# A change to a kernel

A Trainium2 kernel in Tile. Each change is traced through the code before it is run; then its result is given, and at the end why.

## The inputs

From the reference program:

~~~python
D_MODEL = 2048
BATCH = 1
SEQ = 512
DEPTH = 1
CHUNK = 64
N_MIXERS = 2
N_RWKV = (DEPTH + N_MIXERS - 1) // N_MIXERS
N_MAMBA = DEPTH // N_MIXERS
RWKV_HEAD = 64
RWKV_HEADS = D_MODEL // RWKV_HEAD
LORA_DECAY = 96
LORA_ICLR = 96
LORA_VALUE = 64
LORA_GATE = 256
GN_EPS = 64e-5
SSM_INNER = 2 * D_MODEL
SSM_HEAD = 64
SSM_HEADS = SSM_INNER // SSM_HEAD
SSM_GROUPS = 8
SSM_HPG = SSM_HEADS // SSM_GROUPS
SSM_STATE = 128
SSM_CONV = 4
SSM_BC = SSM_GROUPS * SSM_STATE
SSM_CONV_DIM = SSM_INNER + 2 * SSM_BC
SSM_PROJ = SSM_INNER + SSM_CONV_DIM + SSM_HEADS
FFN_HIDDEN = 5504
FFN_CONV = 3
RMS_EPS = 1e-6
N_MOD = 6
kernel_name = "rwkv7_mamba2_convffn_sandwich_adaln_trunk"
~~~

The reference program's inputs, by name, type and shape:

~~~text
x: float32 [1, 512, 2048]
c: float32 [1, 2048]
ada_w: float32 [2048, 12288]
ada_b: float32 [12288]
ada_table: float32 [1, 12288]
norm_mix_pre: float32 [1, 2048]
norm_mix_post: float32 [1, 2048]
norm_ffn_pre: float32 [1, 2048]
norm_ffn_post: float32 [1, 2048]
rwkv_mu: float32 [1, 6, 2048]
rwkv_w_rkv: float32 [1, 3, 2048, 2048]
rwkv_w0: float32 [1, 2048]
rwkv_w1: float32 [1, 2048, 96]
rwkv_w2: float32 [1, 96, 2048]
rwkv_a0: float32 [1, 2048]
rwkv_a1: float32 [1, 2048, 96]
rwkv_a2: float32 [1, 96, 2048]
rwkv_v0: float32 [0, 2048]
rwkv_v1: float32 [0, 2048, 64]
rwkv_v2: float32 [0, 64, 2048]
rwkv_g1: float32 [1, 2048, 256]
rwkv_g2: float32 [1, 256, 2048]
rwkv_k_k: float32 [1, 2048]
rwkv_k_a: float32 [1, 2048]
rwkv_r_k: float32 [1, 32, 64]
rwkv_ln_w: float32 [1, 2048]
rwkv_ln_b: float32 [1, 2048]
rwkv_w_o: float32 [1, 2048, 2048]
ssm_w_in: float32 [0, 2048, 10304]
ssm_conv_w: float32 [0, 4, 6144]
ssm_conv_b: float32 [0, 6144]
ssm_dt_bias: float32 [0, 64]
ssm_a_log: float32 [0, 64]
ssm_d: float32 [0, 64]
ssm_norm: float32 [0, 4096]
ssm_w_out: float32 [0, 4096, 2048]
ffn_w_in: float32 [1, 2048, 11008]
ffn_conv_w: float32 [1, 3, 11008]
ffn_conv_b: float32 [1, 11008]
ffn_w_out: float32 [1, 5504, 2048]
~~~

## The kernel

This version passes the check below.

~~~python
from contextlib import ExitStack, nullcontext
import numpy as np
import concourse.bacc as bacc
import concourse.bass as bass
import concourse.tile as tile
from concourse import mybir
from concourse.bass_utils import run_bass_kernel_spmd
F32 = mybir.dt.float32
F32R = mybir.dt.float32r
AF = mybir.ActivationFunctionType
ALU = mybir.AluOpType
T = 512
P = 128
HD = 64
NC = T // HD
CH = 8
NL, NF = 4, 3
W0, N2 = 3, 1
NE = 3
HS = (slice(0, T // 2), slice(T // 2, T))
ALL = slice(0, T)
KAPPA = float(np.exp(-0.5))
RMS_EPS = 1e-6
GN_EPS = 64e-5
VEC_D = ["b0", "b1", "b2", "b3", "b4", "b5", "t0", "t1", "t2", "t3", "t4", "t5", "npre", "npost", "fpre", "fpost",
         "mu0", "mu1", "mu2", "mu3", "mu4", "mu5", "w0", "a0", "kk", "ka", "rk", "lnw", "lnb", "c"]
VI = {n: i for i, n in enumerate(VEC_D)}
class Cfg:
    def __init__(self, D, F, LW, LA, LG):
        self.D, self.F, self.LW, self.LA, self.LG = D, F, LW, LA, LG
        self.KT = D // P
        self.FT = F // P
        self.GT = LG // P
        self.units = plan(self)
        self.nchunks = -(-len(self.units) // CH)
def out_passes(kt):
    sizes = []
    while kt:
        sizes.append(min(kt, 6 if kt > 4 else 4))
        kt -= sizes[-1]
    return sizes
def first_out(kt):
    return max(1, kt - W0), 2 + N2
def out_order(ft, n):
    e = ft - min(ft, NE)
    return [(f, i) for f in range(e) for i in range(n)] + [(f, i) for i in range(n) for f in range(e, ft)]
def plan(g):
    KT, FT, GT = g.KT, g.FT, g.GT
    u = []
    nv0 = min(3, KT - 2) if KT > 2 else 0
    for kt in range(KT):
        u += [("w1", kt, 0), ("a1", kt, 0)] + [("g1", kt, j) for j in range(GT)]
        u += [("v", kt, b) for b in range(nv0)]
    for b in range(nv0, KT - 2):
        u += [("v", kt, b) for kt in range(KT)]
    u += [("v", kt, b) for kt in range(KT) for b in (KT - 2, KT - 1)]
    for b in range(KT - 2):
        u += [("k", kt, b) for kt in range(KT // 2)] + [("w2", 0, b), ("a2", 0, b)]
        u += [("k", kt, b) for kt in range(KT // 2, KT)]
    u += [(n, 0, KT - 2) for n in ("w2", "a2")]
    u += [("k", kt, b) for kt in range(KT) for b in (KT - 2, KT - 1)]
    u += [(n, 0, KT - 1) for n in ("w2", "a2")]
    for b in range(KT):
        u += [("r", kt, b) for kt in range(KT)]
        if b:
            u += [("g2", j, b - 1) for j in range(GT)]
    w0, n0 = first_out(KT)
    u += [("wo", kt, 0) for kt in range(w0)] + [("g2", j, KT - 1) for j in range(GT)]
    u += [("wo", kt, b) for b in range(1, n0) for kt in range(w0)]
    u += [("wo", kt, b) for kt in range(w0, KT) for b in range(n0)]
    for b in range(n0, KT - NL):
        u += [("wo", kt, b) for kt in range(KT)]
    for _ in range(2):
        u += [("wo", kt, b) for b in range(KT - NL, KT) for kt in range(KT)]
    for _ in range(2):
        u += [("fi", kt, q * FT + j) for kt in range(KT) for j in range(NF) for q in (0, 1)]
    for j in range(NF, FT):
        u += [("fi", kt, q * FT + j) for q in (0, 1) for kt in range(KT)]
    b0 = 0
    for n in out_passes(KT):
        for _ in range(1 if b0 + n < KT else 2):
            u += [("fo", f, b0 + i) for f, i in out_order(FT, n)]
        b0 += n
    return u
def consts():
    i = np.arange(P)
    col = {}
    parts = []
    def add(name, a):
        col[name] = (sum(p.shape[1] for p in parts), a.shape[1])
        parts.append(a.astype(np.float32))
    h, m = i // HD, i % HD
    j = np.arange(HD)
    add("id64", (m[:, None] == j[None]).astype(np.float32))
    add("bo", (h[:, None] == h[None]).astype(np.float32))
    add("cen", np.eye(P) - (h[:, None] == h[None]) / 64.0)
    strict = (j[None] < m[:, None]).astype(np.float32)
    add("m1", np.concatenate([strict, np.ones((P, HD)), strict], 1))
    incl = (m[:, None] <= j[None]).astype(np.float32)
    one = np.ones((P, HD), np.float32)
    hA = (h == 0)[:, None]
    add("m2", np.concatenate([np.where(hA, one, incl), np.where(hA, incl, one)], 1))
    add("mq0", np.concatenate([np.where(hA, one, incl), one], 1))
    add("mq1", np.concatenate([one, np.where(hA, incl, one)], 1))
    sc = np.ones((P, T), np.float32)
    sc[:, ::HD] = 0
    add("scan", sc)
    add("sel", (i % 32 == 0).astype(np.float32)[:, None])
    return np.concatenate(parts, 1), col
CONST, CCOL = consts()
def body(ctx, tc, g, ap):
    nc = tc.nc
    KT, FT, GT, D = g.KT, g.FT, g.GT, g.D
    V, S, G, PE = nc.vector, nc.scalar, nc.gpsimd, nc.tensor
    PSUM, DRAM = bass.MemoryType.PSUM, bass.MemoryType.DRAM
    cp = ctx.enter_context(tc.tile_pool(name="cp", bufs=1))
    wp = ctx.enter_context(tc.tile_pool(name="wp", bufs=1))
    pp = ctx.enter_context(tc.tile_pool(name="pp", bufs=1, space=PSUM))
    dp = ctx.enter_context(tc.tile_pool(name="dp", bufs=1, space=DRAM))
    def bank(i, shape=(P, T)):
        return pp.tile(list(shape), F32, tag=f"b{i}", name=f"bk{i}")
    def dram(name, shape):
        return dp.tile(list(shape), F32, tag=name, name=name)
    vec = cp.tile([P, len(VEC_D), KT], F32, name="vec")
    S.dma_start(vec, ap["vec"])
    fvec = cp.tile([P, 4, 2 * FT], F32, name="fvec")
    S.dma_start(fvec, ap["fvec"])
    ones = cp.tile([P, P], F32, name="ones")
    V.memset(ones, 1.0)
    def vc(name, kt):
        return vec[:, VI[name], kt:kt + 1]
    eps_r = cp.tile([P, 1], F32, name="eps_r")
    V.memset(eps_r, RMS_EPS)
    eps_g = cp.tile([P, 1], F32, name="eps_g")
    V.memset(eps_g, GN_EPS)
    bt = cp.tile([P, 6, KT], F32, name="bt")
    V.tensor_tensor(bt, vec[:, 0:6, :], vec[:, 6:12, :], ALU.add)
    oka = cp.tile([P, KT], F32, name="oka")
    V.tensor_scalar(oka, vec[:, VI["ka"], :], -1.0, 1.0, ALU.mult, ALU.add)
    csig = cp.tile([P, KT], F32, name="csig")
    S.activation(csig, vec[:, VI["c"], :], AF.Sigmoid)
    cs = cp.tile([P, KT], F32, name="cs")
    V.tensor_tensor(cs, csig, vec[:, VI["c"], :], ALU.mult)
    shm = cp.tile([P, KT], F32, name="shm")
    sm = cp.tile([P, KT], F32, name="sm")
    mods = {q: cp.tile([P, KT], F32, name=f"mod{q}") for q in (2, 3, 4, 5)}
    wst = {"load": 0, "split": 0, "use": 0, "raw": {}, "half": {}}
    def w_load():
        c = wst["load"]
        if c >= g.nchunks:
            return
        r = wp.tile([P, CH * P], F32, tag="wr", name="wr", bufs=3)
        nc.sync.dma_start(r, ap["w"][c])
        wst["raw"][c] = r
        wst["load"] = c + 1
    def w_split():
        h = wst["split"]
        c, o = h // 2, (h % 2) * (CH // 2) * P
        if c >= g.nchunks:
            return
        n = CH // 2 * P
        r = wst["raw"][c][:, o:o + n]
        hi = wp.tile([P, n], F32R, tag="wh", name="wh", bufs=4)
        lo = wp.tile([P, n], F32R, tag="wl", name="wl", bufs=4)
        S.copy(hi, r)
        V.tensor_tensor(lo, r, hi.bitcast(F32), ALU.subtract)
        wst["half"][h] = (hi, lo)
        wst["split"] = h + 1
    def unit(*key):
        i = wst["use"]
        assert g.units[i] == key, (i, g.units[i], key)
        h = i // (CH // 2)
        while wst["load"] < min(g.nchunks, h // 2 + 3):
            w_load()
        while wst["split"] <= min(2 * g.nchunks - 1, h + 2):
            w_split()
        hi, lo = wst["half"][h]
        o = (i % (CH // 2)) * P
        wst["use"] = i + 1
        return hi[:, o:o + P], lo[:, o:o + P]
    sides, fast = [], []
    nt = [0]
    def tick():
        nt[0] += 1
        for s in list(sides):
            for _ in range(2 if s in fast and nt[0] % 2 else 1):
                if next(s, "end") == "end":
                    sides.remove(s)
                    break
    def drain(*gens):
        while any(s in sides for s in gens):
            tick()
    def mm3(out, key, x, start, stop, m=P, kp=P, cs=ALL):
        wh, wl = unit(*key)
        xh, xl = x
        PE.matmul(out[:, cs], wh[0:kp, 0:m], xh[0:kp, cs], start=start, stop=False)
        PE.matmul(out[:, cs], wh[0:kp, 0:m], xl[0:kp, cs], start=False, stop=False)
        PE.matmul(out[:, cs], wl[0:kp, 0:m], xh[0:kp, cs], start=False, stop=stop)
        tick()
    def split(pool, src, tag, bufs, parts=P, tagl=None):
        hi = pool.tile([P, T], F32R, tag=tag + "h", name=tag + "h", bufs=bufs)
        lo = pool.tile([P, T], F32R, tag=tag + "l", name=tag + "l", bufs=bufs)
        S.copy(hi[0:parts], src)
        V.tensor_tensor(lo[0:parts], src, hi[0:parts].bitcast(F32), ALU.subtract)
        return hi, lo
    def rstd(pool, acc, b, name):
        ps = bank(b)
        PE.matmul(ps, ones, acc, start=True, stop=True)
        return rstd_of(pool, ps, name)
    def rstd_of(pool, ps, name):
        r = pool.tile([P, T], F32, tag=name, name=name)
        S.activation(r, ps, AF.Ln, bias=eps_r, scale=1.0 / D)
        S.activation(r, r, AF.Exp, scale=-0.5)
        return r
    def exps(after, *acts):
        with tc.issue_after(after.ins):
            last = S.preload_act_table_set("natural_log_exp_and_others")
        for a in acts:
            with tc.issue_after(last.ins):
                last = S.activation(*a[0], **a[1])
        return last
    XB = KT + 1
    xp = ctx.enter_context(tc.tile_pool(name="xp", bufs=1))
    early = ExitStack()
    kp_ = early.enter_context(tc.tile_pool(name="kcp", bufs=1))
    cst = kp_.tile([P, CONST.shape[1]], F32, name="cst")
    S.dma_start(cst, ap["cst"])
    def K(name):
        o, n = CCOL[name]
        return cst[:, o:o + n]
    lp = early.enter_context(tc.tile_pool(name="lp", bufs=1))
    d_th, d_al = dram("d_th", (P, T)), dram("d_al", (P, T))
    d_sg = [dram(f"d_sg{j}", (P, T)) for j in range(GT)]
    d_xk = [dram(f"d_xk{i}", (P, T)) for i in range(KT)]
    d_xr = [dram(f"d_xr{i}", (P, T)) for i in range(KT)]
    d_v = [dram(f"d_v{i}", (P, T)) for i in range(KT)]
    d_vt = [dram(f"d_vt{i}", (T, P)) for i in range(KT)]
    d_y = [dram(f"d_y{i}", (P, T)) for i in range(KT)]
    d_x1 = [dram(f"d_x1{i}", (P, T)) for i in range(KT)]
    hp_stack = ExitStack()
    hp = hp_stack.enter_context(tc.tile_pool(name="hp", bufs=1))
    h_t = [hp.tile([P, T + 1], F32, tag=f"h{k}", name=f"h{k}") for k in range(KT)]
    s1 = ExitStack()
    sp = s1.enter_context(tc.tile_pool(name="sp", bufs=1))
    crep = sp.tile([P, KT, 32], F32, name="crep")
    V.tensor_copy(crep, cs.unsqueeze(2).to_broadcast([P, KT, 32]))
    ada_q = {}
    def ada_load(kt):
        if kt < KT:
            hs = []
            hk = -(-KT // 2)
            for q in range(0, KT, hk):
                t = sp.tile([P, hk, 2 * P], F32, tag="ada", name="ada", bufs=3)
                n = min(hk, KT - q)
                nc.sync.dma_start(t[:, 0:n], ap["ada1"][kt, :, q:q + n])
                hs += [t[:, i] for i in range(n)]
            ada_q[kt] = hs
    acc = sp.tile([P, T], F32, name="acc")
    for kt in range(KT):
        nc.sync.dma_start(h_t[kt][:, 1:T + 1], ap["xT"][kt])
    ada_load(0)
    ada_load(1)
    for kt in range(KT):
        xt = h_t[kt][:, 1:T + 1]
        if kt == 0:
            S.activation(acc, xt, AF.Square)
        else:
            sq = sp.tile([P, T], F32, tag="xn", name="sq", bufs=3)
            S.activation(sq, xt, AF.Square)
            V.tensor_tensor(acc, acc, sq, ALU.add)
    rs1 = rstd(sp, acc, 0, "rs1")
    def gemv(kt):
        if kt >= KT:
            return
        ps = bank(7)
        rows = ada_q.pop(kt)
        for q in range(KT):
            j = q % 4
            PE.matmul(ps[32 * j:32 * j + 32, 0:2 * P], crep[:, q], rows[q], start=q < 4, stop=q >= KT - 4)
        ev = sp.tile([P, 2 * P], F32, tag="ev", name="ev", bufs=2)
        n = min(4, KT) * 32
        S.copy(ev[0:n], ps[0:n, 0:2 * P])
        ada_q[("ev", kt)] = (ev, n)
    def gsel(kt):
        if kt >= KT:
            return
        ev, n = ada_q.pop(("ev", kt))
        ps = bank(7)
        for q in range(2):
            PE.matmul(ps[:, q:q + 1], ev[0:n, q * P:(q + 1) * P], K("sel")[0:n], start=True, stop=True)
        V.tensor_tensor(shm[:, kt:kt + 1], ps[:, 0:1], bt[:, 0, kt:kt + 1], ALU.add)
        V.tensor_tensor(sm[:, kt:kt + 1], ps[:, 1:2], bt[:, 1, kt:kt + 1], ALU.add)
        V.tensor_scalar(sm[:, kt:kt + 1], sm[:, kt:kt + 1], 1.0, vc("npre", kt), ALU.add, ALU.mult)
    def hslot():
        return (xp.tile([P, T], F32R, tag="xh", name="xh", bufs=XB), xp.tile([P, T], F32R, tag="xl", name="xl", bufs=XB))
    def split_to(hl, src):
        S.copy(hl[0], src)
        V.tensor_tensor(hl[1], src, hl[0].bitcast(F32), ALU.subtract)
        return hl
    nv0 = min(3, KT - 2) if KT > 2 else 0
    lbank = [bank(0), bank(1)] + [bank(2 + j) for j in range(GT)]
    vbank = [bank(4 + j) for j in range(nv0)]
    xv = [None] * KT
    xxs = {}
    def pre(kt):
        if kt >= KT:
            return
        h = h_t[kt]
        xn = sp.tile([P, T], F32, tag="xn", name="xn", bufs=3)
        G.tensor_tensor(xn, h[:, 1:T + 1], rs1, ALU.mult)
        V.memset(h[:, 0:1], 0.0)
        S.activation(h[:, 1:T + 1], xn, AF.Identity, bias=shm[:, kt:kt + 1], scale=sm[:, kt:kt + 1])
        xxs[kt] = sp.tile([P, T], F32, tag="xx", name="xx", bufs=2)
        G.tensor_tensor(xxs[kt], h[:, 0:T], h[:, 1:T + 1], ALU.subtract)
    gemv(0)
    gsel(0)
    pre(0)
    gemv(1)
    gsel(1)
    for kt in range(KT):
        ada_load(kt + 2)
        h, xx = h_t[kt], xxs.pop(kt)
        pre(kt + 1)
        def mixed(m):
            t = sp.tile([P, T], F32, tag="xm", name="xm", bufs=4)
            V.scalar_tensor_tensor(t, xx, vc(f"mu{m}", kt), h[:, 1:T + 1], ALU.mult, ALU.add)
            return t
        st, en = kt == 0, kt == KT - 1
        gemv(kt + 2)
        xw = split(sp, mixed(3), "t", 2)
        mm3(lbank[0][0:g.LW], ("w1", kt, 0), xw, st, en, m=g.LW)
        xa = split(sp, mixed(4), "t", 2)
        mm3(lbank[1][0:g.LA], ("a1", kt, 0), xa, st, en, m=g.LA)
        xg = split(sp, mixed(5), "t", 2)
        for j in range(GT):
            mm3(lbank[2 + j], ("g1", kt, j), xg, st, en)
        xv[kt] = split_to(hslot(), mixed(2))
        gsel(kt + 2)
        for j in range(nv0):
            mm3(vbank[j], ("v", kt, j), xv[kt], st, en)
    for src, n, fn, dst in [(lbank[0], g.LW, AF.Tanh, d_th), (lbank[1], g.LA, AF.Copy, d_al)] + [
            (lbank[2 + j], P, AF.Sigmoid, d_sg[j]) for j in range(GT)]:
        t = sp.tile([P, T], F32, tag="xm", name="lr", bufs=4)
        S.activation(t[0:n], src[0:n], fn)
        G.dma_start(dst[0:n], t[0:n])
    s1.close()
    def ada_jobs(pool, vis, bk, pace, KS=2, bufs=2, eng=None, extra=0):
        eng = eng or V
        QC = min(512, D)
        nb = QC // P
        todo = [(vi, q, k0) for vi in vis for q in range(D // QC) for k0 in range(0, KT, KS)]
        got = {}
        done = []
        def fetch(i):
            if i < len(todo):
                vi, q, k0 = todo[i]
                got[i] = pool.tile([P, KS, QC], F32, tag="js", name="js", bufs=bufs)
                (G if eng is G else nc.sync).dma_start(got[i], ap["ada2"][vi - 2, q, :, k0:k0 + KS])
        def finish():
            vi, q, a = done.pop()
            ps = bank(bk)
            for b in range(nb):
                PE.matmul(ps[:, b:b + 1], a[:, b * P:(b + 1) * P], ones[:, 0:1], start=True, stop=True)
                yield
            V.tensor_tensor(mods[vi][:, q * nb:(q + 1) * nb], ps[:, 0:nb], bt[:, vi, q * nb:(q + 1) * nb], ALU.add)
        for i in range(bufs):
            fetch(i)
        yield
        t = 0
        for n, (vi, q, k0) in enumerate(todo):
            if k0 == 0:
                a = pool.tile([P, QC], F32, tag="ja", name="ja", bufs=1)
            w = got.pop(n)
            for i in range(KS):
                k = k0 + i
                if k == 0:
                    eng.tensor_scalar(a, w[:, i], cs[:, k:k + 1], None, ALU.mult)
                elif eng is G:
                    G.tensor_tensor(w[:, i], w[:, i], cs[:, k:k + 1].to_broadcast([P, QC]), ALU.mult)
                    G.tensor_tensor(a, a, w[:, i], ALU.add)
                else:
                    eng.scalar_tensor_tensor(a, w[:, i], cs[:, k:k + 1], a, ALU.mult, ALU.add)
                if i == KS - 1:
                    fetch(n + bufs)
                if k0 >= KT // 2 and done:
                    yield from finish()
                t += 1
                yield
                if t % pace[0] < pace[1]:
                    yield
                for _ in range(extra):
                    yield
            if k0 + KS >= KT:
                done.append((vi, q, a))
        for _ in range(6):
            yield
        yield from finish()
    vp_stack = ExitStack()
    vp = vp_stack.enter_context(tc.tile_pool(name="vp", bufs=1))
    def v_out(ps, b):
        vs = vp.tile([P, T], F32, tag="vs", name="vs", bufs=2)
        S.copy(vs, ps)
        G.dma_start(d_v[b], vs)
        yield
        tp = bank(2 + b % 2)
        for q in range(T // P):
            PE.matmul(tp[:, q * P:(q + 1) * P], vs[:, q * P:(q + 1) * P], K("cen"), start=True, stop=True)
        vt = vp.tile([P, T // P, P], F32, tag="vt", name="vt", bufs=2)
        V.tensor_copy(vt, tp.rearrange("p (q c) -> p q c", c=P))
        G.dma_start(d_vt[b].rearrange("(q p) c -> p q c", p=P), vt)
        yield
    def x_rest():
        for kt in range(KT):
            h = h_t[kt]
            xx = vp.tile([P, T], F32, tag="xx", name="xx", bufs=2)
            V.tensor_tensor(xx, h[:, 0:T], h[:, 1:T + 1], ALU.subtract)
            for m, d in ((1, d_xk), (0, d_xr)):
                t = vp.tile([P, T], F32, tag=f"xm{m}", name="xm", bufs=2)
                V.scalar_tensor_tensor(t, xx, vc(f"mu{m}", kt), h[:, 1:T + 1], ALU.mult, ALU.add)
                G.dma_start(d[kt], t)
                yield
    xrest = x_rest()
    sides.append(xrest)
    jobs = ada_jobs(vp, (4,), 7, (4, 1), 1)
    vouts = [v_out(vbank[j], j) for j in range(nv0)]
    for o in vouts:
        next(o)
    sides += vouts
    def kinner(name, b, x, ps, cs=ALL):
        for kt in range(KT):
            mm3(ps, (name, kt, b), x[kt], kt == 0, kt == KT - 1, cs=cs)
        return ps
    for b in range(nv0, KT - 2):
        ps = kinner("v", b, xv, bank(b % 2))
        o = v_out(ps, b)
        next(o)
        sides.append(o)
        if xrest not in sides and jobs is not None:
            sides.append(jobs)
            xk_jobs, jobs = jobs, None
    drain(xrest)
    def next_x(dst, x, kt):
        t = lp.tile([P, T], F32, tag="rl", name="rl", bufs=3)
        nc.sync.dma_start(t, dst[kt])
        x[kt] = split_to(hslot(), t)
    def kouter(name, blocks, banks, x, after=None):
        ps = [bank(b) for b in banks]
        for kt in range(KT):
            for i, b in enumerate(blocks):
                mm3(ps[i], (name, kt, b), x[kt], kt == 0, kt == KT - 1)
            if after:
                after(kt)
        return ps
    xk = [None] * KT
    pv = kouter("v", (KT - 2, KT - 1), (0, 1), xv, lambda kt: next_x(d_xk, xk, kt))
    vl = [v_out(pv[i], KT - 2 + i) for i in range(2)]
    for o in vl:
        next(o)
    for o in vl:
        for _ in o:
            pass
    drain(xk_jobs)
    vp_stack.close()
    hp_stack.close()
    lop = early.enter_context(tc.tile_pool(name="lop", bufs=1))
    ip = early.enter_context(tc.tile_pool(name="ip", bufs=1))
    sc = early.enter_context(tc.tile_pool(name="sc", bufs=1))
    ss_stack = ExitStack()
    pool_of = [ss_stack.enter_context(tc.tile_pool(name="scn1", bufs=1))]
    def c2(tag, bufs=1, shape=(P, NC, HD)):
        return pool_of[0].tile(list(shape), F32, tag=tag, name=tag, bufs=bufs)
    BND = [c2(f"bnd{i}", 1, (P, NC, 3, HD)) for i in range(2)]
    AB = c2("Ab", 1, (P, NC, P))
    V.memset(AB, 0.0)
    for t in BND:
        V.tensor_copy(t[:, :, 1], K("id64").unsqueeze(1).to_broadcast([P, NC, HD]))
    def lasting(tag, shape):
        return sc.tile(list(shape), F32, tag=tag, name=tag)
    TT, BH = lasting("tt", (P, NC, P)), lasting("bh", (P, NC, P))
    RI = lasting("ri", (P, 2, NC, HD))
    LH = [lasting(f"lh{i}", (P, NC, P)) for i in range(2)]
    RH = [lasting(f"rh{i}", (P, 2, NC, HD)) for i in range(2)]
    def fixed_parts():
        V.memset(TT, 0.0)
        yield
        V.memset(BH, 0.0)
        for i, hv in enumerate(HV):
            idb = K("id64")[hv].unsqueeze(1).to_broadcast([HD, NC, HD])
            yield
            V.tensor_copy(LH[i][hv, :, i * HD:i * HD + HD], idb)
            yield
            V.tensor_copy(RH[i][hv, 1 - i], idb)
            yield
            V.tensor_copy(RI[hv, 1 - i], idb)
    fixed = fixed_parts()
    lor = {}
    def lora_load(name, d, n):
        t = lp.tile([P, T], F32, tag="rl", name="rl", bufs=3)
        nc.sync.dma_start(t[0:n], d[0:n])
        lor[name] = split(lop, t[0:n], "lo" + name[-1], 1, n)
    lora_load("w0", d_th, g.LW)
    lora_load("w1", d_al, g.LA)
    d_bnd = [dram(f"d_bnd{i}", (P, NC, 3, HD)) for i in range(KT)]
    d_gs = [dram(f"d_gs{i}", (P, NC, 3 * HD)) for i in range(KT)]
    d_e = [dram(f"d_e{i}", (P, NC, HD)) for i in range(KT)]
    d_kp = [dram(f"d_kp{i}", (P, NC, HD)) for i in range(KT)]
    BP = 4 if KT % 4 == 0 else 2
    NB = KT // BP
    BLK = BP * 32
    d_tn = [dram(f"d_tn{i}", (BP, 2, 2, NC, 32, 32)) for i in range(NB)]
    d_tt = [dram(f"d_tt{i}", (BP, 2, 2, NC, 32, 32)) for i in range(NB)]
    HV = (slice(0, HD), slice(HD, P))
    def flat(t):
        return t.rearrange("p c i -> p (c i)")
    prior = []
    def stage1(p, kps, zps):
        kf = kps
        sw = c2("sw")
        with tc.issue_after(prior[0].ins) if prior else nullcontext():
            swi = S.activation(flat(sw), zps[0], AF.Sigmoid, bias=vc("w0", p))
        a = c2("a")
        with tc.issue_after(swi.ins):
            ai = S.activation(flat(a), zps[1], AF.Sigmoid, bias=vc("a0", p))
        sq = c2("sq")
        with tc.issue_after(ai.ins):
            sqi = S.activation(flat(sq), kf, AF.Square, scale=vc("kk", p))
        yield
        ssp = bank(4)
        PE.matmul(ssp, K("bo"), flat(sq), start=True, stop=True)
        csu = c2("cs")
        V.tensor_tensor_scan(flat(csu), K("scan"), flat(sw), 0.0, ALU.mult, ALU.add)
        E = c2("v", 2, (P, NC, HD + 1))
        V.memset(E[:, :, 0:1], 1.0)
        yield
        Ei = c2("Ei")
        ei = exps(sqi, ((E[:, :, 1:HD + 1], csu, AF.Exp), dict(scale=-KAPPA)), ((Ei, csu, AF.Exp), dict(scale=KAPPA)))
        f = c2("sw")
        V.tensor_scalar(flat(f), flat(a), vc("ka", p), oka[:, p:p + 1], ALU.mult, ALU.add)
        rs = c2("sq")
        V.tensor_scalar(flat(rs), ssp, 1e-24, None, ALU.max)
        yield
        with tc.issue_after(ei.ins):
            S.activation(rs, rs, AF.Ln)
            prior[:] = [S.activation(rs, rs, AF.Exp, scale=-0.5)]
        kp = c2("kp")
        V.tensor_tensor(flat(kp), flat(f), kf, ALU.mult)
        G.dma_start(d_kp[p], kp)
        G.dma_start(d_e[p], E[:, :, 1:HD + 1])
        bnd = BND[p % 2]
        yield
        kk = rs
        V.scalar_tensor_tensor(flat(kk), kf, vc("kk", p), flat(rs), ALU.mult, ALU.mult)
        for i, hv in enumerate(HV):
            V.tensor_tensor(bnd[hv, :, 2 - 2 * i], kp[hv], Ei[hv], ALU.mult)
        yield
        for i, hv in enumerate(HV):
            V.scalar_tensor_tensor(AB[hv, :, HD - i * HD:P - i * HD], kk[hv], -1.0, E[hv, :, 0:HD], ALU.mult, ALU.mult)
        b = c2("cs")
        V.tensor_tensor(flat(b), flat(kk), flat(a), ALU.mult)
        for i, hv in enumerate(HV):
            V.tensor_tensor(bnd[hv, :, 2 * i], b[hv], Ei[hv], ALU.mult)
        G.dma_start(d_bnd[p], bnd)
        yield
        gs = c2("big", 1, (P, NC, 3 * HD))
        for c0 in range(0, NC, 2):
            gp = bank(5 + (c0 // 2) % 2, (P, 2, 3 * HD))
            for c in (c0, c0 + 1):
                PE.matmul(gp[:, c - c0], AB[:, c], bnd[:, c].rearrange("p s i -> p (s i)"), start=True, stop=True)
            V.tensor_tensor(gs[:, c0:c0 + 2], gp, K("m1").unsqueeze(1).to_broadcast([P, 2, 3 * HD]), ALU.mult)
            yield
        G.dma_start(d_gs[p], gs)
        yield
    def inverse(n):
        A = ip.tile([P, 32, 32], F32, tag="ia", name="ia")
        X = ip.tile([P, 32, 32], F32, tag="ix", name="ix")
        t = ip.tile([P, 32 * 8 + 16], F32, tag="it", name="it")
        for _ in range(8):
            yield
        for q in range(BP):
            for h in range(2):
                for d in range(2):
                    o = ((q * 2 + h) * 2 + d) * NC
                    f = 2 * HD * (1 - h) + d * 32
                    src = d_gs[n * BP + q][h * HD + d * 32:h * HD + d * 32 + 32, :, f:f + 32]
                    nc.sync.dma_start(A[o:o + NC], src.rearrange("t c j -> c t j"))
            yield
        V.memset(X[0:BLK], 0.0)
        Xf = X.rearrange("p i j -> p (i j)")
        V.memset(Xf[0:BLK, 0:1024:33], 1.0)
        for _ in range(8):
            yield
        for j in range(31):
            m, w = 31 - j, j + 1
            tv = t[0:BLK, 0:m * w].rearrange("p (i q) -> p i q", q=w)
            G.tensor_tensor(tv, A[0:BLK, j + 1:32, j:j + 1].to_broadcast([BLK, m, w]),
                            X[0:BLK, j:j + 1, 0:w].to_broadcast([BLK, m, w]), ALU.mult)
            G.tensor_tensor(X[0:BLK, j + 1:32, 0:w], X[0:BLK, j + 1:32, 0:w], tv, ALU.add)
            yield
        G.tensor_copy(A[0:BLK], X[0:BLK].rearrange("p i j -> p j i"))
        fl = "a h d c i j -> (a h d c) i j"
        G.dma_start(d_tn[n].rearrange(fl), X[0:BLK])
        G.dma_start(d_tt[n].rearrange(fl), A[0:BLK])
        yield
    def load_a(p):
        n, q = p // BP, p % BP
        rhs, ab, tn = (sc.tile([P, NC, n], F32, tag=t, name=t) for t, n in (("rhs", P), ("ab", 32), ("tn", 32)))
        for i, hv in enumerate(HV):
            nc.sync.dma_start(rhs[hv], d_gs[p][hv, :, HD * i:HD * i + P])
            o = 2 * HD * (1 - i)
            nc.sync.dma_start(ab[i * HD + 32:i * HD + 64], d_gs[p][i * HD + 32:i * HD + 64, :, o:o + 32])
        for h in range(2):
            nc.sync.dma_start(tn[h * HD:h * HD + 32], d_tn[n][q, h, 0].rearrange("c i j -> i c j"))
            for d in range(2):
                o = h * HD + d * 32
                nc.sync.dma_start(TT[o:o + 32, :, o:o + 32], d_tt[n][q, h, d].rearrange("c i j -> i c j"))
        return rhs, ab, tn
    def load_b(p):
        for i, hv in enumerate(HV):
            nc.sync.dma_start(BH[hv, :, HD - i * HD:P - i * HD], d_bnd[p][hv, :, 2 * i])
        E = sc.tile([P, NC, HD], F32, tag="E", name="E")
        nc.sync.dma_start(E, d_e[p])
        return E
    def load_k(p):
        kp = c2("kp")
        nc.sync.dma_start(kp, d_kp[p])
        return kp
    def load_v(p, h):
        t = svs[h] = c2(f"sv{h}", 1, (P, NC // 2, 2, HD))
        vt = d_vt[p][h * T // 2:(h + 1) * T // 2].rearrange("(c t) (h i) -> h t c i", t=HD, i=HD)
        nc.sync.dma_start(t[HD:P, :, 0], vt[0])
        nc.sync.dma_start(t[0:HD, :, 1], vt[1])
        if h == 0:
            V.memset(t[0:HD, 0, 0], 0.0)
            V.memset(t[HD:P, 0, 1], 0.0)
    def solve(p):
        rhs, ab, tn = ld_a.pop(p)
        up = bank(3, (P, NC, 32))
        us = ab
        for c in range(NC):
            for h in range(2):
                lo = slice(h * HD + 32, h * HD + 64)
                PE.matmul(up[h * HD:h * HD + 32, c], ab[lo, c], TT[lo, c, lo], start=True, stop=True)
        S.copy(us[0:32], up[0:32])
        S.copy(us[64:96], up[64:96])
        yield
        yield
        wz = bank(3, (P, NC, 32))
        for c in range(NC):
            for h in range(2):
                hi = slice(h * HD, h * HD + 32)
                PE.matmul(wz[hi, c], tn[hi, c], us[hi, c], start=True, stop=True)
        V.tensor_copy(TT[0:32, :, 32:64], wz[0:32])
        V.tensor_copy(TT[64:96, :, 96:128], wz[64:96])
        yield
        yield
        for c0 in (0, 4):
            hb = bank(4 if c0 else 3, (P, 4, P))
            for c in range(c0, c0 + 4):
                PE.matmul(hb[:, c - c0], TT[:, c], rhs[:, c], start=True, stop=True)
            cp_ = V.tensor_copy if c0 else S.copy
            cp_(LH[0][HV[1], c0:c0 + 4], hb[HV[1]])
            cp_(LH[1][HV[0], c0:c0 + 4], hb[HV[0]])
            yield
            yield
        if p + 1 < KT:
            ld_a[p + 1] = load_a(p + 1)
    def transfer():
        for p in range(KT):
            while not queue:
                yield
            while p >= 2 and p - 2 not in bonused:
                yield
            rsb = queue.pop(0)
            E, kp = ld_b.pop(p), ld_k.pop(p)
            v = c2("v")
            nc.sync.dma_start(v, d_v[p])
            el = c2("el", 2, (P, NC))
            V.tensor_copy(el, E[:, :, HD - 1])
            for i, hv in enumerate(HV):
                V.tensor_tensor(RI[hv, i], rsb[hv], E[hv], ALU.mult)
                S.copy(RH[i][hv, i], RI[hv, i])
            yield
            rkr = c2("sq")
            V.scalar_tensor_tensor(flat(rkr), flat(rsb), vc("rk", p), flat(kp), ALU.mult, ALU.mult)
            taken.add(p)
            yield
            for c0 in (0, 4):
                gb = bank(5 if c0 else 3, (P, 4, 2, HD))
                for c in range(c0, c0 + 4):
                    PE.matmul(gb[:, c - c0], BH[:, c], RI[:, :, c], start=True, stop=True)
                for i in range(2):
                    o = HV[1 - i]
                    V.tensor_tensor(RH[i][o, :, c0:c0 + 4].rearrange("p q c i -> p c q i"), gb[o],
                                    K("m2")[o].rearrange("p (q i) -> p q i", i=HD).unsqueeze(1).to_broadcast([HD, 4, 2, HD]), ALU.mult)
                yield
                yield
            grammed.add(p)
            bb = bank(2)
            PE.matmul(bb, K("bo"), flat(rkr), start=True, stop=True)
            bv = c2("bv", 2)
            V.tensor_tensor(flat(bv), bb, flat(v), ALU.mult)
            yield
            qzs = [None, None]
            for h in range(2):
                while at[0] < 8 * (p - 1) + 4 + 4 * h:
                    yield
                qzs[h] = [c2(f"qz{i}{h}", 1, (P, 2, NC // 2, HD)) for i in range(2)]
                for i in range(2):
                    qb = bank(4 + i, (P, 4, 2, HD))
                    for c in range(4):
                        PE.matmul(qb[:, c], LH[i][:, 4 * h + c], RH[i][:, :, 4 * h + c], start=True, stop=True)
                    V.tensor_tensor(qzs[h][i].rearrange("p q c i -> p c q i"), qb,
                                    K(f"mq{i}").rearrange("p (q i) -> p q i", i=HD).unsqueeze(1).to_broadcast([P, 4, 2, HD]), ALU.mult)
                    yield
                ready[(p, h)] = (qzs[h], el, bv)
            if p + 1 < KT:
                for i, hv in enumerate(HV):
                    nc.sync.dma_start(LH[i][hv, :, HD - i * HD:P - i * HD], d_bnd[p + 1][hv, :, 2 - 2 * i])
                ld_b[p + 1], ld_k[p + 1] = load_b(p + 1), load_k(p + 1)
                yield from solve(p + 1)
    def chain():
        for p in range(KT):
            yp = bank((1, 7)[p % 2])
            for c in range(NC):
                while (p, c // 4) not in ready:
                    yield
                qz, el, bv = ready[(p, c // 4)]
                sv, q = svs[c // 4][:, c % 4], c % 4
                if c < NC - 1:
                    sb = bank(6, (P, HD))
                    for i, hv in enumerate(HV):
                        PE.matmul(sb[hv], qz[i][:, 1 - i, q], sv[:, i], start=True, stop=True)
                    sn = svs[(c + 1) // 4][:, (c + 1) % 4]
                    for i, hv in enumerate(HV):
                        if c % 2:
                            V.tensor_scalar(sn[hv, i], sb[hv], el[hv, c:c + 1], None, ALU.mult)
                        else:
                            S.activation(sn[hv, i], sb[hv], AF.Copy, scale=el[hv, c:c + 1])
                for i, hv in enumerate(HV):
                    PE.matmul(yp[hv, c * HD:(c + 1) * HD], sv[:, i], qz[i][:, i, q], start=True, stop=True)
                at[0] += 1
                if c % 4 == 3 and p + 1 < KT:
                    load_v(p + 1, c // 4)
                yield
                yield
            tail = norm(p, yp, bv)
            next(tail)
            sides.append(tail)
    def norm(p, yp, bv):
        sqy = c2("sqy")
        sqi = S.activation(flat(sqy), yp, AF.Square)
        yield
        vb = bank(2)
        PE.matmul(vb, K("bo"), flat(sqy), start=True, stop=True)
        rs = c2("sqy")
        exps(sqi, ((flat(rs), vb, AF.Ln), dict(bias=eps_g, scale=1.0 / HD)), ((rs, rs, AF.Exp), dict(scale=-0.5)))
        yield
        cen = rs
        V.scalar_tensor_tensor(flat(cen), yp, vc("lnw", p), flat(rs), ALU.mult, ALU.mult)
        V.scalar_tensor_tensor(flat(cen), flat(bv), vc("lnb", p), flat(cen), ALU.add, ALU.add)
        bonused.add(p)
        while p not in zgs:
            yield
        y = c2("y")
        V.tensor_tensor(flat(y), flat(cen), flat(zgs.pop(p)), ALU.mult)
        G.dma_start(d_y[p], flat(y))
        normed.add(p)
    def lora2(p):
        zw, za = bank(2), bank(3)
        mm3(zw, ("w2", 0, p), lor["w0"], True, True, kp=g.LW)
        mm3(za, ("a2", 0, p), lor["w1"], True, True, kp=g.LA)
        return zw, za
    sides.append(fixed)
    inv = [inverse(n) for n in range(NB)]
    begun = set()
    def invert_ready(done):
        for n in range(NB):
            if n not in begun and done >= (n + 1) * BP:
                begun.add(n)
                sides.append(inv[n])
    s1_of = None
    kb = (0, 1, 7)
    for b in range(KT - 2):
        ps = bank(kb[b % 3])
        for kt in range(KT):
            if kt == KT // 2:
                z = lora2(b)
            mm3(ps, ("k", kt, b), xk[kt], kt == 0, kt == KT - 1)
        if s1_of is not None:
            drain(s1_of)
        invert_ready(b)
        s1_of = stage1(b, ps, z)
        next(s1_of)
        sides.append(s1_of)
    if s1_of is not None:
        drain(s1_of)
    z = lora2(KT - 2)
    xr = [None] * KT
    pk = kouter("k", (KT - 2, KT - 1), (kb[(KT - 2) % 3], kb[(KT - 1) % 3]), xk, lambda kt: next_x(d_xr, xr, kt))
    s1_of = stage1(KT - 2, pk[0], z)
    next(s1_of)
    z = lora2(KT - 1)
    def last_two():
        yield from s1_of
        yield from stage1(KT - 1, pk[1], z)
    s1_last = last_two()
    sides.append(s1_last)
    fast.append(s1_last)
    for j in range(GT):
        lora_load("g" + str(j), d_sg[j], P)
    zgs = {}
    yx = [None] * KT
    def gate(p):
        while len(normed) < p - 1:
            tick()
        zg = bank(2)
        for j in range(GT):
            mm3(zg, ("g2", j, p), lor["g" + str(j)], j == 0, j == GT - 1)
        zgs[p] = c2("zg", 2)
        S.copy(flat(zgs[p]), zg)
    ld_a, ld_b, ld_k = {}, {}, {}
    queue, normed, bonused, taken, grammed = [], set(), set(), set(), set()
    svs, at, ready = [None, None], [0], {}
    s2_a, s2_b = transfer(), chain()
    opened, jobs = [], []
    def begin():
        while fixed in sides or inv[0] in sides:
            yield
        ld_a[0], ld_b[0] = load_a(0), load_b(0)
        for i, hv in enumerate(HV):
            nc.sync.dma_start(LH[i][hv, :, HD - i * HD:P - i * HD], d_bnd[0][hv, :, 2 - 2 * i])
        while s1_last in sides:
            yield
        invert_ready(KT)
        ss_stack.close()
        pool_of[0] = ss_stack.enter_context(tc.tile_pool(name="scn2", bufs=1))
        opened.append(True)
        ld_k[0] = load_k(0)
        yield from solve(0)
        load_v(0, 0)
        load_v(0, 1)
        jobs.append(ada_jobs(pool_of[0], (2,), 2, (1, 1), 1, 2, G, 2))
        sides.extend((s2_a, s2_b, jobs[0]))
    sides.append(begin())
    for b in range(KT):
        ps = bank((kb[KT % 3], kb[(KT - 2) % 3])[b] if b < 2 else 0)
        for kt in range(KT):
            mm3(ps, ("r", kt, b), xr[kt], kt == 0, kt == KT - 1)
            if b == KT - 1 and kt in normed:
                next_x(d_y, yx, kt)
        if b:
            while not opened:
                tick()
            gate(b - 1)
        drain(inv[min(b + 1, KT - 1) // BP])
        while len(taken) < b - 1:
            tick()
        rsb = sc.tile([P, NC, HD], F32, tag="rsb", name="rsb", bufs=2)
        S.copy(flat(rsb), ps)
        queue.append(rsb)
    w0, n0 = first_out(KT)
    po = [None] * n0
    for b in range(n0):
        if b == 1:
            while len(grammed) < KT:
                tick()
            gate(KT - 1)
        if b == 2:
            while (KT - 1, 1) not in ready:
                tick()
        po[b] = bank((0, 3, 5, 4)[b])
        for kt in range(w0):
            if yx[kt] is None:
                while kt not in normed:
                    tick()
                next_x(d_y, yx, kt)
            mm3(po[b], ("wo", kt, b), yx[kt], kt == 0, False)
    for kt in range(w0, KT):
        while kt not in normed:
            tick()
        next_x(d_y, yx, kt)
        for b in range(n0):
            mm3(po[b], ("wo", kt, b), yx[kt], False, kt == KT - 1)
    drain(s2_a, s2_b)
    drain(jobs[0])
    ss_stack.close()
    early.close()
    ap_ = ctx.enter_context(tc.tile_pool(name="actp", bufs=1))
    def spare(i, name):
        return ap_.tile([P, T], F32, tag=f"act{FT - 1 - i}", name=name)
    gm, sf, gf = (cp.tile([P, KT], F32, name=n) for n in ("gm", "sf", "gf"))
    V.tensor_scalar(sf, mods[4], 1.0, None, ALU.add)
    V.tensor_tensor(sf, sf, vec[:, VI["fpre"], :], ALU.mult)
    yo = [None] * KT
    acc1, accx, rs2, rs3 = (spare(KT + i, n) for i, n in enumerate(("acc1", "accx", "rs2", "rs3")))
    xts, sqs, hts, hus = ([spare(KT + o + i, n) for i in range(m)] for o, m, n in (
        (4, 6, "xt"), (10, 2, "osq"), (12, 2, "ht"), (14, 2, "hu")))
    def block_out(b, ps, acc, dst, sq, cs=ALL):
        S.copy(dst[:, cs], ps[:, cs])
        if b == 0:
            S.activation(acc[:, cs], ps[:, cs], AF.Square)
        else:
            S.activation(sq[:, cs], ps[:, cs], AF.Square)
            V.tensor_tensor(acc[:, cs], acc[:, cs], sq[:, cs], ALU.add)
    def rstd_to(r, acc, b, cs):
        ps = bank(b)
        PE.matmul(ps[:, cs], ones, acc[:, cs], start=True, stop=True)
        S.activation(r[:, cs], ps[:, cs], AF.Ln, bias=eps_r, scale=1.0 / D)
        S.activation(r[:, cs], r[:, cs], AF.Exp, scale=-0.5)
    h2 = [None] * KT
    made, used = [0, 0], [0]
    def between(h):
        cs = HS[h]
        for kt in range(min(4, KT)):
            nc.sync.dma_start(xts[kt % 6][:, cs], ap["xT"][kt, :, cs])
        rstd_to(rs2, acc1, 7, cs)
        yield
        for kt in range(KT):
            if kt + 4 < KT:
                nc.sync.dma_start(xts[(kt + 4) % 6][:, cs], ap["xT"][kt + 4, :, cs])
            y = yo[kt][:, cs]
            V.scalar_tensor_tensor(y, y, gm[:, kt:kt + 1], rs2[:, cs], ALU.mult, ALU.mult)
            V.tensor_tensor(y, y, xts[kt % 6][:, cs], ALU.add)
            if kt == 0:
                S.activation(accx[:, cs], y, AF.Square)
            else:
                sq = sqs[kt % 2][:, cs]
                S.activation(sq, y, AF.Square)
                G.tensor_tensor(accx[:, cs], accx[:, cs], sq, ALU.add)
            for _ in range(3 + h):
                yield
        rstd_to(rs3, accx, 7, cs)
        yield
        for kt in range(KT):
            while h == 0 and used[0] < kt:
                yield
            t, u = hts[kt % 2][:, cs], hus[kt % 2][:, cs]
            G.tensor_tensor(t, yo[kt][:, cs], rs3[:, cs], ALU.mult)
            S.activation(u, t, AF.Identity, bias=mods[3][:, kt:kt + 1], scale=sf[:, kt:kt + 1])
            if h == 0:
                h2[kt] = hslot()
            S.copy(h2[kt][0][:, cs], u)
            V.tensor_tensor(h2[kt][1][:, cs], u, h2[kt][0][:, cs].bitcast(F32), ALU.subtract)
            made[h] += 1
            yield
        if h:
            for kt in range(KT):
                G.dma_start(d_x1[kt], yo[kt])
                yield
    for b in range(KT - NL):
        ps = po[b] if b < n0 else kinner("wo", b, yx, bank((2, 6)[b % 2]))
        yo[b] = spare(b, "yo")
        block_out(b, ps, acc1, yo[b], sqs[b % 2])
        if b == 1:
            jobs = ada_jobs(ap_, (3,), 7, (1, 1), 1, 3)
            sides.append(jobs)
    for b in range(KT - NL, KT):
        yo[b] = spare(b, "yo")
    halves = [between(0), between(1)]
    drain(jobs)
    V.tensor_tensor(gm, mods[2], vec[:, VI["npost"], :], ALU.mult)
    for h in range(2):
        for i in range(NL):
            b = KT - NL + i
            ps = bank((0, 1, 2, 3, 4, 5, 0, 1)[(NL * h + i) % 8])
            for kt in range(KT):
                mm3(ps, ("wo", kt, b), yx[kt], kt == 0, kt == KT - 1, cs=HS[h])
                if h and i == NL - 1:
                    used[0] += 1
            block_out(b, ps, acc1, yo[b], sqs[b % 2], HS[h])
        sides.append(halves[h])
    act = [None] * FT
    def conv(ps, c, tag):
        u = ap_.tile([P, T], F32, tag=tag, name=tag, bufs=2)
        S.activation(u, ps, AF.Identity, bias=fvec[:, 3, c:c + 1], scale=fvec[:, 2, c:c + 1])
        V.scalar_tensor_tensor(u[:, 1:T], ps[:, 0:T - 1], fvec[:, 1, c:c + 1], u[:, 1:T], ALU.mult, ALU.add)
        V.scalar_tensor_tensor(u[:, 2:T], ps[:, 0:T - 2], fvec[:, 0, c:c + 1], u[:, 2:T], ALU.mult, ALU.add)
        return u
    def hidden(j, pg, pv):
        ug = conv(pg, j, "ug")
        S.activation(ug, ug, AF.Silu)
        uv = conv(pv, FT + j, "uv")
        act[j] = ap_.tile([P, T], F32, tag=f"act{j}", name="act")
        V.tensor_tensor(act[j], ug, uv, ALU.mult)
    order = (2, 3, 6, 4, 5, 0, 1)
    pf = [bank(order[i]) for i in range(2 * NF)]
    for h in range(2):
        for kt in range(KT):
            while made[h] <= kt:
                tick()
            for j in range(NF):
                for q in range(2):
                    mm3(pf[2 * j + q], ("fi", kt, q * FT + j), h2[kt], kt == 0, kt == KT - 1, cs=HS[h])
    nb = 2 * NF
    jobs = ada_jobs(ap_, (5,), 7, (8, 7), 1, 3)
    sides.append(jobs)
    for j in range(NF):
        hidden(j, pf[2 * j], pf[2 * j + 1])
    for j in range(NF, FT):
        pq = []
        for q in range(2):
            ps = bank(order[nb % 7])
            nb += 1
            pq.append(kinner("fi", q * FT + j, h2, ps))
        hidden(j, *pq)
    drain(jobs)
    V.tensor_tensor(gf, mods[5], vec[:, VI["fpost"], :], ALU.mult)
    acc2 = ap_.tile([P, T], F32, name="acc2")
    rs4 = ap_.tile([P, T], F32, name="rs4")
    fo = [None] * KT
    def last(h, b):
        cs = HS[h]
        rstd_to(rs4, acc2, b, cs)
        yield
        for kt in range(KT):
            if h:
                xt = ap_.tile([P, T], F32, tag=f"act{kt % FT}", name="x1t")
            else:
                xt = ap_.tile([P, T], F32, tag="uv", name="x1t", bufs=2)
            nc.sync.dma_start(xt[:, cs], d_x1[kt][:, cs])
            e = G if h and kt % 4 == 3 else V
            if e is V:
                V.scalar_tensor_tensor(fo[kt][:, cs], fo[kt][:, cs], gf[:, kt:kt + 1], rs4[:, cs], ALU.mult, ALU.mult)
            else:
                S.activation(fo[kt][:, cs], fo[kt][:, cs], AF.Copy, scale=gf[:, kt:kt + 1])
                G.tensor_tensor(fo[kt][:, cs], fo[kt][:, cs], rs4[:, cs], ALU.mult)
            e.tensor_tensor(xt[:, cs], fo[kt][:, cs], xt[:, cs], ALU.add)
            nc.sync.dma_start(ap["out"][kt, :, cs], xt[:, cs])
            yield
    b0 = 0
    nb = 0
    for n in out_passes(KT):
        end = b0 + n == KT
        for h in range(2 if end else 1):
            cs = HS[h] if end else ALL
            pf = [bank((nb + i) % 8) for i in range(n)]
            nb += n
            ahl = {}
            for f, i in out_order(FT, n):
                for e in range(f, min(f + 3, FT)):
                    if e not in ahl:
                        ahl[e] = hslot()
                        S.copy(ahl[e][0][:, cs], act[e][:, cs])
                        V.tensor_tensor(ahl[e][1][:, cs], act[e][:, cs], ahl[e][0][:, cs].bitcast(F32), ALU.subtract)
                mm3(pf[i], ("fo", f, b0 + i), ahl[f], f == 0, f == FT - 1, cs=cs)
                if f == FT - 1:
                    b = b0 + i
                    if h == 0:
                        fo[b] = xp.tile([P, T], F32, tag="xh" if b % 2 else "xl", name="fo", bufs=XB)
                    sq = ap_.tile([P, T], F32, tag="ug", name="osq", bufs=2)
                    block_out(b, pf[i], acc2, fo[b], sq, cs)
            if end:
                tail = last(h, (nb + 4) % 8)
                if h:
                    for _ in tail:
                        pass
                else:
                    sides.append(tail)
        b0 += n
    while sides:
        tick()
WMAP = [("w1", "rwkv_w1"), ("a1", "rwkv_a1"), ("g1", "rwkv_g1"), ("w2", "rwkv_w2"), ("a2", "rwkv_a2"), ("g2", "rwkv_g2"),
        ("wo", "rwkv_w_o"), ("fi", "ffn_w_in"), ("fo", "ffn_w_out")]
def layout(x):
    D, F = x["x"].shape[-1], x["ffn_w_out"].shape[1]
    g = Cfg(D, F, x["rwkv_w1"].shape[2], x["rwkv_a1"].shape[2], x["rwkv_g1"].shape[2])
    KT, FT = g.KT, g.FT
    w = {s: x[n][0] for s, n in WMAP}
    w["r"], w["k"], w["v"] = x["rwkv_w_rkv"][0]
    tiles = np.zeros((g.nchunks * CH, P, P), np.float32)
    for i, (n, r, c) in enumerate(g.units):
        t = w[n][r * P:(r + 1) * P, c * P:(c + 1) * P]
        tiles[i, :t.shape[0], :t.shape[1]] = t
    a = {"w": np.ascontiguousarray(tiles.reshape(g.nchunks, CH, P, P).transpose(0, 2, 1, 3).reshape(g.nchunks, P, CH * P))}
    ada = x["ada_w"].reshape(KT, P, 6, KT, P)
    a["ada1"] = np.ascontiguousarray(ada[:, :, 0:2].transpose(3, 1, 0, 2, 4).reshape(KT, P, KT, 2 * P))
    q = min(512, D)
    a["ada2"] = np.ascontiguousarray(
        x["ada_w"].reshape(KT, P, 6, D // q, q)[:, :, 2:].transpose(2, 3, 1, 0, 4))
    cols = list(x["ada_b"].reshape(6, D)) + list(x["ada_table"][0].reshape(6, D))
    cols += [x[n][0] for n in ("norm_mix_pre", "norm_mix_post", "norm_ffn_pre", "norm_ffn_post")]
    cols += list(x["rwkv_mu"][0])
    cols += [x[n][0].reshape(D) for n in ("rwkv_w0", "rwkv_a0", "rwkv_k_k", "rwkv_k_a", "rwkv_r_k", "rwkv_ln_w", "rwkv_ln_b")]
    cols += [x["c"][0]]
    a["vec"] = np.ascontiguousarray(np.stack(cols).reshape(len(VEC_D), KT, P).transpose(2, 0, 1))
    f = np.concatenate([x["ffn_conv_w"][0], x["ffn_conv_b"]], 0)
    a["fvec"] = np.ascontiguousarray(f.reshape(4, 2 * FT, P).transpose(2, 0, 1))
    a["xT"] = np.ascontiguousarray(x["x"][0].T.reshape(KT, P, T))
    a["cst"] = CONST
    return g, a
def kernel(**inputs):
    g, arrays = layout({n: np.asarray(v) for n, v in inputs.items()})
    nc = bacc.Bacc("TRN2", target_bir_lowering=False, num_devices=1)
    ap = {n: nc.dram_tensor(n, v.shape, mybir.dt.from_np(v.dtype), kind="ExternalInput").ap() for n, v in arrays.items()}
    ap["out"] = nc.dram_tensor("out", (g.KT, P, T), F32, kind="ExternalOutput").ap()
    with tile.TileContext(nc, schedule_with_timeline_sim=True) as tc:
        with ExitStack() as ctx:
            body(ctx, tc, g, ap)
    r = run_bass_kernel_spmd(nc, [arrays], core_ids=[0])
    out = r.results[0]["out"]
    return np.ascontiguousarray(out.reshape(g.D, T).T)[None]
~~~

## The check

Each version is built for the chip and then run in the instruction-level simulator with its race detector on. The run must end, and the outputs must be finite and agree with the reference within bounds. A version can fail by a data race, a semaphore race, a deadlock, NaN or inf, wrong values, a read of memory that it has not written, or a refusal by the build. The simulator fills memory that was never written with NaN and refuses most reads of bytes that still belong to an earlier tile. Tile gives a tile its slot at its first write; tiles of one tag take their slots in the order in which the code first writes them, while other ready work may be reordered; a deadlock over slots is found when the kernel is built.

## Change 1, to the kernel above

~~~diff
--- before.py
+++ after.py
@@ -17,6 +17,7 @@
 NL, NF = 4, 3
 W0, N2 = 3, 1
 NE = 3
+ORD = 'V'
 HS = (slice(0, T // 2), slice(T // 2, T))
 ALL = slice(0, T)
 KAPPA = float(np.exp(-0.5))
@@ -108,10 +109,22 @@
     add("sel", (i % 32 == 0).astype(np.float32)[:, None])
     return np.concatenate(parts, 1), col
 CONST, CCOL = consts()
+class InOrder:
+    def __init__(self, tc, engine):
+        self.tc, self.engine, self.last = tc, engine, None
+    def __getattr__(self, name):
+        f = getattr(self.engine, name)
+        if name == "dma_start":
+            return f
+        def call(*a, **k):
+            with self.tc.issue_after(self.last.ins) if self.last is not None else nullcontext():
+                self.last = f(*a, **k)
+            return self.last
+        return call
 def body(ctx, tc, g, ap):
     nc = tc.nc
     KT, FT, GT, D = g.KT, g.FT, g.GT, g.D
-    V, S, G, PE = nc.vector, nc.scalar, nc.gpsimd, nc.tensor
+    V, S, G, PE = (InOrder(tc, e) if n in ORD else e for n, e in zip("VSGP", (nc.vector, nc.scalar, nc.gpsimd, nc.tensor)))
     PSUM, DRAM = bass.MemoryType.PSUM, bass.MemoryType.DRAM
     cp = ctx.enter_context(tc.tile_pool(name="cp", bufs=1))
     wp = ctx.enter_context(tc.tile_pool(name="wp", bufs=1))
~~~

### Trace

1. The diff, in its order.
 - Hunk 1 adds `ORD = 'V'`. It touches no buffer.
 - Hunk 2 adds class `InOrder`. Every call other than `dma_start` is traced under `tc.issue_after(self.last.ins)` and stored as `self.last`.
 - Hunk 3 replaces `V` by `InOrder(tc, nc.vector)`. `S`, `G` and `PE` stay bare, because only "V" is in `ORD`. No tag, bank, shape or index changes. The whole change is that Vector instructions execute in the order in which the code traces them.

2. Does the wrapper break any use of `V`? `eng = eng or V` works, since the object is truthy. `e is V` compares one object with itself. `cp_ = V.tensor_copy if c0 else S.copy` obtains a callable. `InOrder` sets `tc`, `engine` and `last` in `__init__`, so `__getattr__` is not reached for them. The first call gets `nullcontext()`. The edge joins two instructions of one engine, and `exps` already places such an edge on a pair that also has a read-after-write. This closes.

3. What can a total order on Vector forbid? A new tile of a tag whose slots are all held waits for every accessor of the old tile whose slot it takes. If an accessor is a Vector instruction traced after another Vector instruction that needs the new tile, the order closes a cycle. Places to look are those where a tile is still read after its tag has been taken again.

4. Weight ring: `unit` loads chunks up to `h // 2 + 2` (3 `wr` slots) and splits halves up to `h + 2` (3 live, 4 slots). The last use of each old half is traced before its slot is retaken. Closed.

5. `xh`/`xl`, 17 slots: `next_x` is called after the `mm3` of that `kt`. `between(0)` waits on `used[0] < kt`. Traced readers precede writers. Closed.

6. Phase one: `xx` has 2 slots for `kt` and `kt+1`; `th`/`tl` are used at once. With three `v_out` in 2 `vs` slots, the third `S.copy` waits for the PE reads of the first, which are traced later. Those need no later Vector work, so it closes.

7. `ja`, `bufs=1`: the new `a` is first written at `k0 == 0`, while the old one is read by `PE.matmul` in `finish()` at `k0 >= KT // 2`, traced later. With `eng` V, does this lock? The PE reads need the old `a`, `ones` and bank 7. In those phases bank 7 has no other user, and its former reader is an earlier Vector add. PE is not ordered, so those matmuls go ahead. Closed for jobs (4,), (3,) and (5,).

8. Jobs (2,) run as `ada_jobs(pool_of[0], (2,), 2, (1, 1), 1, 2, G, 2)`: bank 2, engine G. `finish()` takes `ps = bank(bk)`, emits 4 matmuls with a `yield` after each, and only then `V.tensor_tensor(mods[vi]..., ps[:, 0:nb], ...)`. Bank 2 is also taken in `transfer` (`bb = bank(2)`), `norm` (`vb`) and `gate` (`zg`), with one slot `b2`. Question: is one of these traced between the first matmul of `finish` and its Vector add, with a dependent Vector instruction before that add? The ticks have to be counted.

9. Let tick 1 be the first `mm3` of r block 0. `s1_last` needs 22 calls (10 remaining yields, 11 more, the end) at alternating 2 and 1 per tick, so it ends at tick 15. `begin` goes on in that tick. `solve(0)` yields 8 times, ticks 15 to 22. At tick 23 `sides.extend((s2_a, s2_b, jobs[0]))` runs, so each first runs at tick 24, in the order transfer, chain, jobs.

10. `transfer`, p=0: start 24, `rkr` 25, the gb pair 26 to 29, `bb` and `bv` at 30, the four qb steps 31 to 34, `solve(1)` yields 35 to 42, p=1 starts at 43. The period is 19, so `bb` of p is at 30+19p, if nothing blocks.

11. Does anything block it? Block b of the main loop takes 16 + GT = 18 ticks, and its `rsb` is pushed after tick 34+18(b-1); `transfer` p starts at 24+19p, later than that. Chain p=0 runs c at 33, 35, ..., 47, and `norm(0)` starts at 49, has `vb` at 50 and `cen` at 51, so `bonused` of p-2 is set before p. `at` reaches 4 at tick 39 and 8 at 47, before the needs of p=1 at 50 and 52. The main loop's waits on `normed` and `taken` hold too: for b=15, norm(12) is at 279 against 284, and taken(13) at 272 against 286. No block arises.

12. Jobs: tick 24 fetches. Each step takes 4 ticks (one yield, the pace yield, two extra). Step n is at 25+4n. For q=1 the first `k0 >= 8` with `done` is n=24, tick 121. `finish` matmuls are at 121, 122, 123, 124 and the Vector add at 125. `bb` of p=5 is at 30+95 = 125, and `transfer` stands before jobs in `sides`, so `bb` and `bv` are traced before the add. `gate(5)` also takes bank 2, at 123 and 124.

13. That meeting rests on one tick, so the others are counted. n=25 is at 129, n=40 at 189, window 189 to 193; `bb` is at 182 and 201, `vb` at 183 and 202, clear. n=41 is at 197, n=56 at 257, window 257 to 261. `bb` of p=12 is at 30+228 = 258, well inside. A miscount of one tick does not take it out.

14. The cycle, for p=12: `PE.matmul(bb, K("bo"), flat(rkr), ...)` is the first write of a new `b2` tile. It waits for release of `finish`'s `ps`, whose last accessor is `V.tensor_tensor(mods[vi]...)`. That add is traced at 261. `V.tensor_tensor(flat(bv), bb, flat(v), ALU.mult)` is traced at 258 and needs `bb`. With `InOrder` the add may not go before `bv`. So bv → bb → release of ps → add → bv. Before the change the add could run ahead of `bv`, since it needs only the four matmuls on the old `a`.

15. Can the slot be given the other way, `bb` first? Tiles of one tag are first written in code order, and `ps` has its first matmul at tick 257 (121 for the first window). `bb` cannot overtake it. The cycle does not depend on timing.

16. Remaining places: `sqy` of p+1 comes after `gate(p)`, because `rsb` p+1 is pushed after it; `el`, `bv` and `qz` are guarded by `bonused` and `at`. The `fi` banks use order (2,3,6,4,5,0,1), without 7. `last` uses banks 4 and 0, whose readers are traced before. All close.

17. Weighing: no operand, space or value changes, and real dependences are still tracked, so races and wrong values have no source. The one fault is the Vector order against the single slot of bank 2 while `finish` is open across ticks. It is met at tick 125 and again at 258. The forecast is a slot deadlock found when the kernel is built.

Verdict before the run: it deadlocks (chance of passing: 5 in 100).

### Result

The version deadlocked.

~~~text
DeadlockException: Deadlock detected!
Tile xh_10155 (needed by I-10157, InstTensorCopy from kernel.py::310) is waiting for a slot of tag 'xh' (without tag= or offset=, a tile's tag is its name) of pool 'xp' (bufs=17); all of that tag's slots are held by xh_10146, xh_5495, xh_5517, xh_5533, xh_5553, xh_5569, xh_5591, xh_5607, xh_5627, xh_5643, xh_5665, xh_5680, xh_5696, xh_5708, xh_5726, xh_5738, xh_5754.
Tile v_8002 (needed by I-8003, InstDMACopy from kernel.py::689) is waiting for a slot of tag 'v' (without tag= or offset=, a tile's tag is its name) of pool 'scn2' (bufs=1); all of that tag's slots are held by v_7689.
Tile rl_10201 (needed by I-10202, InstDMACopy from kernel.py::457) is waiting for a slot of tag 'rl' (without tag= or offset=, a tile's tag is its name) of pool 'lp' (bufs=3); all of that tag's slots are held by rl_10144, rl_10153, rl_10190.
Tile sv0_7948 (needed by I-7949, InstDMACopy from kernel.py::643) is waiting for a slot of tag 'sv0' (without tag= or offset=, a tile's tag is its name) of pool 'scn2' (bufs=1); all of that tag's slots are held by sv0_7637.
Tile rhs_7989 (needed by I-7992, InstDMACopy from kernel.py::621) is waiting for a slot of tag 'rhs' (without tag= or offset=, a tile's tag is its name) of pool 'sc' (bufs=1); all of that tag's slots are held by rhs_7676.
Tile E_8163 (needed by I-8164, InstDMACopy from kernel.py::634) is waiting for a slot of tag 'E' (without tag= or offset=, a tile's tag is its name) of pool 'sc' (bufs=1); all of that tag's slots are held by E_7858.
Tile kp_8165 (needed by I-8166, InstDMACopy from kernel.py::638) is waiting for a slot of tag 'kp' (without tag= or offset=, a tile's tag is its name) of pool 'scn2' (bufs=1); all of that tag's slots are held by kp_7860.
Tile bk2_7742 (needed by I-7743, InstMatmult from kernel.py::209) is waiting for a slot of tag 'b2' of pool 'pp' (bufs=1); all of that tag's slots are held by bk2_7736.
[cut]
~~~

## Trying a fix

Steps 8 and 12 found it: `bk2_7736` is `finish()`'s `ps` from tick 121. `bk2_7742`, first written by `mm3`'s matmul at line 209, is `gate(5)`'s `zg`, queued before `bb`. `InOrder` puts `bv` before the releasing add. A repair must trace bank 2's matmuls and add without yielding.

~~~diff
--- before.py
+++ after.py
@@ -375,5 +375,6 @@
             for b in range(nb):
                 PE.matmul(ps[:, b:b + 1], a[:, b * P:(b + 1) * P], ones[:, 0:1], start=True, stop=True)
-                yield
+                if bk == 7:
+                    yield
             V.tensor_tensor(mods[vi][:, q * nb:(q + 1) * nb], ps[:, 0:nb], bt[:, vi, q * nb:(q + 1) * nb], ALU.add)
         for i in range(bufs):
~~~

On bank 2 the four matmuls and the add are now traced in one step, so neither `zg`, `bb` nor `vb` can come between them, whatever the tick. Jobs (2,) move four ticks earlier per window; their GpSimd sums need no later Vector result. `zg` still spans ticks, but ScalarE reads it and its weights were split earlier. Bank 7 jobs keep their order and have that bank alone. A hidden later cycle is the remaining risk. Chance of passing: 88 in 100.

The patched version passed the check.

The pass, not run on a chip, confirms that bank 2's cycle is gone with the Vector order kept; it does not test the forecast's "four ticks earlier per window". The patch cures the fault. It gives up the spacing of `finish`'s matmuls over ticks for jobs (2,). "A repair must" is too strong: exempting that add from the `InOrder` edge would also break the cycle. No other place needs mending.

## Why change 1 failed

The rule is one slot per bank tag, filled in first-write order. It comes from `bufs=1` and from the check's description; the edge that closes it into a cycle comes from `issue_after`. Before the change the same lines passed because the add into `mods[vi]` may run ahead of `bv`: it needs no later tile of bank 2.

On a chip. The build stops while the instructions are being ordered, so no program exists and nothing reaches a chip.

The trace in hindsight. The trace's forecast was right, by the right cause. Steps 8, 12 and 14 decided it, and their counts hold: `bb` of p=5 at 125 meets the add, and p=12 gives 258 inside 257 to 261.

Step 7 is false in "its former reader is an earlier Vector add" for two of its jobs. For jobs (5,) the preceding bank 7 tile is `rstd_to`'s in `between(1)`, read by `S.activation`; for jobs (3,) it is a chain `yp`, last read by a Vector `scalar_tensor_tensor`. The closure survives. Step 1 counts three hunks where the diff prints two: the class and the rebinding of `V` stand in one hunk. Nothing later rests on that.

Step 14 traced p=12, whereas the message's bank pair fits the first meeting, with `zg` queued between `ps` and `bb`; step 12 had noted `gate(5)`. The failing run settles the first meeting, and no run shows the one at 258 by itself. Step 13's "A miscount of one tick does not take it out" is too strong for `bb` alone: at 257 `transfer`, which stands before jobs, would trace `bb` ahead of `finish()`'s first matmul. That window would still be met through `vb` of `norm(11)`, which by the trace's period is at 259, with the Vector instruction `cen`, which needs it through ScalarE's `rs`, at 260. Step 13 also leaves out the last `finish()`, at 299 to 303, which by the same count meets no other tile of bank 2.

To carry over. When a change forces one engine into traced order, look in each tag, whatever its number of slots, for a tile whose release depends on an instruction of that engine that is traced after another instruction there that needs, directly or through other engines, a tile waiting for that slot. Where generators interleave, count them tick by tick.
